# A change to a kernel

A Trainium2 kernel in raw Bass. Each change is traced through the code before it is run; then its result is given, and at the end why.

## The inputs

From the reference program:

~~~python
D_MODEL = 1024
BATCH = 1
SEQ = 1024
DEPTH = 1
PLE_DIM = 256
EPS = 1e-6
HG_HEADS = 4
HG_DK = 128
HG_DV = 128
HG_WIDTH = HG_HEADS * HG_DK
HG_CHUNK = 64
RET_HEADS = 4
RET_DK = 128
RET_DV = 256
RET_QK_WIDTH = RET_HEADS * RET_DK
RET_V_WIDTH = RET_HEADS * RET_DV
RET_CHUNK = 128
ROPE_BASE = 10000.0
IN_SPLITS = [HG_WIDTH, HG_WIDTH, HG_WIDTH, HG_WIDTH,
             RET_QK_WIDTH, RET_QK_WIDTH, RET_V_WIDTH, RET_V_WIDTH,
             D_MODEL, D_MODEL]
IN_TOTAL = sum(IN_SPLITS)
N_GROUPS = 4
EXPERTS_PER_GROUP = 8
N_EXPERTS = N_GROUPS * EXPERTS_PER_GROUP
TOP_K_IN_GROUP = 2
D_EXPERT = 256
kernel_name = 'hybrid_hgrn2_retention_hmoe_block'
_drawn_inputs = setup_inputs
def setup_inputs(seed: int = 0) -> dict:
    key = jax.random.key(seed)
    ks = jax.random.split(key, 24)
    f32 = jnp.float32
    def nrm(k, shape, fan):
        return jax.random.normal(k, shape, f32) * (fan ** -0.5)
    def gain(k, shape):
        return 1.0 + 0.02 * jax.random.normal(k, shape, f32)
    return {
        'x': jax.random.normal(ks[0], (BATCH, SEQ, D_MODEL), f32),
        'p': jax.random.normal(ks[1], (DEPTH, BATCH, SEQ, PLE_DIM), f32),
        'mix_norm': gain(ks[2], (DEPTH, D_MODEL)),
        'w_in': nrm(ks[3], (DEPTH, D_MODEL, IN_TOTAL), D_MODEL),
        'hg_lb_logits': 0.5 * jax.random.normal(ks[4], (DEPTH + 1, HG_WIDTH), f32),
        'hg_norm': gain(ks[5], (DEPTH, HG_DV)),
        'ret_norm': gain(ks[6], (DEPTH, RET_DV)),
        'w_branch_a': nrm(ks[7], (DEPTH, HG_WIDTH, D_MODEL), HG_WIDTH),
        'w_branch_b': nrm(ks[8], (DEPTH, RET_V_WIDTH, D_MODEL), RET_V_WIDTH),
        'w_out': nrm(ks[9], (DEPTH, D_MODEL, D_MODEL), D_MODEL),
        'ffn_norm': gain(ks[10], (DEPTH, D_MODEL)),
        'w_router_group': nrm(ks[11], (DEPTH, D_MODEL, N_GROUPS), D_MODEL),
        'b_router_group': 0.01 * jax.random.normal(ks[12], (DEPTH, N_GROUPS), f32),
        'w_router_expert': nrm(ks[13], (DEPTH, D_MODEL, N_EXPERTS), D_MODEL),
        'b_router_expert': 0.01 * jax.random.normal(ks[14], (DEPTH, N_EXPERTS), f32),
        'w_expert_gate': nrm(ks[15], (DEPTH, N_EXPERTS, D_MODEL, D_EXPERT), D_MODEL),
        'w_expert_up': nrm(ks[16], (DEPTH, N_EXPERTS, D_MODEL, D_EXPERT), D_MODEL),
        'w_expert_down': nrm(ks[17], (DEPTH, N_EXPERTS, D_EXPERT, D_MODEL), D_EXPERT),
        'ple_norm': gain(ks[18], (DEPTH, D_MODEL)),
        'w_ple_gate': nrm(ks[19], (DEPTH, D_MODEL, D_MODEL), D_MODEL),
        'w_ple_proj': nrm(ks[20], (DEPTH, PLE_DIM, D_MODEL), PLE_DIM),
        'final_norm': gain(ks[21], (D_MODEL,)),
    }
def setup_inputs(seed=0):
    import zlib
    import numpy as np
    out = dict(_drawn_inputs(seed))
    spreads = {}
    factors = {'hg_norm': 10.97,
     'ret_norm': 11.892,
     'b_router_group': 6.343,
     'b_router_expert': 14.468,
     'ple_norm': 64.0,
     'final_norm': 7.563,
     'ffn_norm': 3.167}
    for name, (base, spread) in spreads.items():
        noise = np.random.default_rng([zlib.crc32(name.encode()), seed]).standard_normal(out[name].shape)
        drawn = base * np.exp(spread * noise) if base else spread * noise
        out[name] = __import__('jax').numpy.asarray(drawn.astype(out[name].dtype))
    for name, factor in factors.items():
        out[name] = (out[name] * factor).astype(out[name].dtype)
    return out
~~~

## The kernel

This version passes the check below. Parts that the changes do not touch are left out, as marked.

~~~python
from contextlib import ExitStack
import numpy as np
import concourse.bass as bass
import concourse.mybir as mybir
F32 = mybir.dt.float32
F32R = mybir.dt.float32r
I32 = mybir.dt.int32
ALU = mybir.AluOpType
ACT = mybir.ActivationFunctionType
AX = mybir.AxisListType
P = 128
S = 1024
# ... lines 13 to 126 left out
    def load(self, sp, i, u, src, kt=KT):
# ... lines 128 to 141 left out
def normalised_values(nc, dram, kept):
    W, BLOCKS, QUARTERS = 512, (HI, RV, RV + 512), 4
    KQ = KT // QUARTERS
    with Memory(nc, "vals") as m:
# ... lines 146 to 157 left out
        consts = m.sem("consts")
        summed, mean_ok, rooted, rstd_ok = m.sem("summed"), m.sem("mean_ok"), m.sem("rooted"), m.sem("rstd_ok")
        scaled, turned_ok, hT_hi_ok, hT_lo_ok = m.sem("scaled"), m.sem("turned_ok"), m.sem("hT_hi_ok"), m.sem("hT_lo_ok")
        w_hi_ok, w_lo_ok, full = m.sem("w_hi_ok"), m.sem("w_lo_ok"), m.sem("full")
# ... lines 162 to 173 left out
        def _(sp):
            def load_x(t):
                sp.dma_start(x(t), dram["x"][t * P:(t + 1) * P, :]).then_inc(x_in[t], 16)
            def load_w(b, n):
                if b:
                    sp.wait_ge(w_hi_ok, 4 * (b - 1) + n + 1)
                src = dram["w_in"].rearrange("(k p) c -> p k c", p=P)[:, quarter(n), BLOCKS[b]:BLOCKS[b] + W]
                sp.dma_start(w_raw[:, b % 2, quarter(n), :], src).then_inc(w_in[n], 16)
            load_x(0)
            sp.dma_start(gain_row[:], dram["mix_norm_row"].to_broadcast([P, D])).then_inc(consts, 16)
            sp.dma_start(ident[:], dram["ident"]).then_inc(consts, 16)
            load_w(0, 0)
            load_x(1)
            for n in range(1, QUARTERS):
                load_w(0, n)
            for t in range(2, TT):
                load_x(t)
            for n in range(QUARTERS):
                load_w(1, n)
# ... lines 193 to 196 left out
            for n in range(QUARTERS):
                load_w(2, n)
# ... lines 199 to 251 left out
        def _(dve):
            def weights(b, n):
                dve.wait_ge(w_hi_ok, 4 * b + n + 1)
                raw = w_raw[:, b % 2, quarter(n), :]
                nc.vector.tensor_tensor(w_lo[:, b % 2, quarter(n), :], raw, w_hi[:, b % 2, quarter(n), :].bitcast(F32),
                                        ALU.subtract).then_inc(w_lo_ok, 1)
# ... lines 258 to 278 left out
            dve.wait_ge(consts, 32)
# ... lines 280 to 304 left out
        def _(pe):
# ... lines 306 to 313 left out
            def products(b, t, halfway=None):
                g = group(b, t)
                store_before(pe, g)
                for k in range(KT):
# ... lines 318 to 321 left out
                    if k % KQ == 0 and t == 0:
                        pe.wait_ge(w_lo_ok, 4 * b + k // KQ + 1)
# ... lines 324 to 329 left out
            pe.wait_ge(consts, 32)
# ... lines 331 to 351 left out
def hgrn_heads(nc, dram, kept):
# ... lines 353 to 355 left out
    with Memory(nc, "hgrn") as m:
# ... lines 357 to 371 left out
        consts, bound_d, bound, zeroed = m.sem("consts"), m.sem("bound_d"), m.sem("bound"), m.sem("zeroed")
# ... lines 373 to 402 left out
        def _(sp):
            sp.dma_start(masks[:], dram["hg_masks"]).then_inc(consts, 16)
            sp.dma_start(logits[:], dram["hg_lb_logits"]).then_inc(consts, 16)
# ... lines 406 to 468 left out
        def _(dve):
# ... lines 470 to 472 left out
            dve.wait_ge(consts, 32)
# ... lines 474 to 646 left out
                keys(i, 0)
                keys(i, 1)
                next_piece(early + 6)
                updates(i, 0)
                updates(i, 1)
                next_piece(early + 7)
                output(i, 0)
                output(i, 1)
def exchange_halves(sp, raw, swapped, copied, swap_ok, i):
    H = P // 2
    sp.wait_ge(copied, 2 * i + 2)
    sp.dma_start(swapped[0:H], raw[H:P]).then_inc(swap_ok, 16)
    sp.dma_start(swapped[H:P], raw[0:H]).then_inc(swap_ok, 16)
def retention_heads(nc, dram, kept):
    NC = TT
    with Memory(nc, "reten") as m:
        SUMS = TT // RET_HEADS
        sq = m.sb("sq", [P, 2, HALF])
        mean, root, rstd = m.sb("mean", [P, TT, HEADS - 1]), m.sb("root", [P, TT, HEADS - 1]), kept["rstd"]
        raw, swapped, copied, swap_ok = kept["raw"], kept["swapped"], kept["copied"], kept["swap_ok"]
        rot = m.sb("rot", [P, 2, S])
        q_in = m.sb("q_in", [P, S])
        k_tok = m.sb("k_tok", [P, NC, P])
        scores = m.sb("scores", [P, NC, P])
        state = m.sb("state", [P, NC, RET_DV])
        cos, sin = m.sb("cos", [P, S]), m.sb("sin", [P, S])
        intra = m.sb("intra", [P, RET_HEADS, P])
        inter = m.sb("inter", [P, RET_HEADS, P])
        to_state = m.sb("to_state", [P, RET_HEADS])
        decay = m.sb("decay", [P, RET_HEADS])
        sums = kept["sums"]
        keys_ps = m.ps("keys", [P, 4, P])
        pairs = m.ps("pairs", [P, 4, P])
        kv = m.ps("kv", [P, 2, RET_DV])
        outs = m.ps("outs", [P, 2, RET_DV])
        consts, zeroed = m.sem("consts"), m.sem("zeroed")
        T_bufs = [Board(nc, kept["start"]).pair(f"T_buf{n}", 197 + 2 * n, [P, HALF]) for n in range(4)]
        T_sum, T_hi_ok, T_lo_ok, T_out = m.sem("T_sum"), m.sem("T_hi_ok"), m.sem("T_lo_ok"), [m.sem(f"T_out{n}") for n in range(4)]
        projected = m.sem("projected")
        parts, rot_ok, q_in_ok = m.sem("parts"), m.sem("rot_ok"), m.sem("q_in_ok")
        k_turned, k_tok_ok = m.sem("k_turned"), m.sem("k_tok_ok")
        paired, scored = m.sem("paired"), m.sem("scored")
        kv_ok, state_ok = m.sem("kv_ok"), m.sem("state_ok")
        out_ok, out_stored = m.sem("out_ok"), m.sem("out_stored")
        squared, reduced = m.sem("squared"), m.sem("reduced")
        means, rooted, rstd_ok = m.sem("means"), m.sem("rooted"), kept["rstd_ok"]
        ring = Ring(nc, m, KT, P, projected, slots=kept["weight_slots"], asked=kept["asked"]["reten"],
                    split=kept["reten_split"])
        values, ident = kept["values"], kept["ident"]
        w_in = dram["w_in"].rearrange("(k p) c -> p k c", p=P)
        SU = NC - 1
        block = m.block()
        def outs_of(g):
            return keys_ps[:].rearrange("p a b -> p (a b)").rearrange("p (u v) -> p u v", u=2) if g % 2 else outs[:]
        def parts_of(i):
            parts = [(values[:, t, 0:HG_W], mean[:, t, 0:HG_HEADS], HG_DV) for t in range(SUMS * i, SUMS * i + SUMS)]
            if i:
                col = HG_W + (i - 1) * RET_DV
                parts += [(values[:, 2 * g:2 * g + 2, col:col + RET_DV], mean[:, 2 * g:2 * g + 2, HG_HEADS + i - 1], RET_DV)
                          for g in range(4)]
            return parts
        def T_high(act, i, n):
            at, buf, out = {1: (3, 2, 48 * i), 2: (5, 2, 48 * i + 16), 4: (7, 2, 48 * i + 32), 3: (10, 1, 32 * i + 16)}[n]
            act.wait_ge(T_sum, 10 * i + at)
            if out:
                act.wait_ge(T_out[buf], out)
            if n != 3 and (n != 1 or i):
                act.wait_ge(T_lo_ok, 4 * i + T_ORDER.index(n))
            nc.scalar.copy(T_bufs[buf][1][:], T_bufs[T_AT[n]][0][:]).then_inc(T_hi_ok, 1)
        def T_store(sp, i, n):
            nth, hi_at, lo_at = T_ORDER.index(n), (1 if n == 3 else 2), T_AT[n]
            for part, buf, ready in ((0, hi_at, T_hi_ok), (1, lo_at, T_lo_ok)):
                sp.wait_ge(ready, 4 * i + nth + 1)
                sp.dma_start(dram["quarter_sums"][n - 1, part, :, i, :], T_bufs[buf][1][:].bitcast(F32)).then_inc(T_out[buf], 16)
        T_ORDER = (1, 2, 4, 3)
        T_AT = {1: 0, 2: 1, 4: 3, 3: 0}
        def parts_before(i):
            return sum(len(parts_of(n)) for n in range(i))
        @block.sync
        def _(sp):
# ... lines 727 to 732 stand in the diff
                    exchange_halves(sp, raw, swapped, copied, swap_ok, i)
                if i + 2 == RET_HEADS:
                    ring.load(sp, i + 1, 0, w_in[:, :, HGATE:HGATE + P])
                    ring.load(sp, i + 1, 1, w_in[:, :, HGATE + P:HGATE + 2 * P])
                if i + 2 < RET_HEADS:
                    ring.load(sp, i + 1, 0, w_in[:, :, RQ + (i + 2) * RET_DK:RQ + (i + 3) * RET_DK])
# ... lines 739 to 745 stand in the diff
            for buf, stores in enumerate((2, 2, 3, 1)):
                sp.wait_ge(T_out[buf], 16 * stores * RET_HEADS)
        @block.scalar
        def _(act):
            def copies(i, u):
                act.wait_ge(rot_ok, 2 * i)
# ... lines 752 to 763 stand in the diff
                    if n == parts_before(i) + SUMS:
                        act.wait_ge(out_stored, 4 * i)
                    to = sq[:, n % 2, :]
                    nc.scalar.activation(to if len(src.shape) == 2 else to.rearrange("p (t c) -> p t c", t=2), src,
                                         ACT.Square).then_inc(squared, 1)
                keys(0)
# ... lines 770 to 777 stand in the diff
                        if i + 2 <= RET_HEADS:
                            ring.split_hi(act, i + 1, u)
                    else:
                        act.wait_ge(kept["asked"]["gate"][u], 16)
# ... lines 782 to 788 stand in the diff
                    nc.scalar.activation(root[:], mean[:], ACT.Sqrt).then_inc(rooted, 1)
                for g in range(4):
                    act.wait_ge(out_ok, 4 * i + g + 1)
                    nc.scalar.copy(values[:, 2 * g:2 * g + 2, HG_W + i * RET_DV:HG_W + (i + 1) * RET_DV],
                                   outs_of(g)).then_inc(out_stored, 1)
            for i in range(RET_HEADS):
                head(i)
        @block.vector
# ... lines 797 to 803 stand in the diff
                nc.vector.tensor_tensor(rot[:], raw[:], bc(cos[:], 1, 2), ALU.mult).then_inc(parts, 1)
            def by_sin(i):
                dve.wait_ge(swap_ok, 32 * i + 32)
                nc.vector.tensor_tensor(swapped[:], swapped[:], bc(sin[:], 1, 2), ALU.mult).then_inc(parts, 1)
# ... lines 808 to 815 stand in the diff
                    nc.vector.tensor_tensor(scores[:, 4 * half:4 * half + 4, :], pairs[:],
                                            intra[:, i:i + 1, :].to_broadcast([P, 4, P]), ALU.mult).then_inc(scored, 1)
                def states(g):
                    dve.wait_ge(kv_ok, 4 * i + g + 1)
                    for c in range(2 * g, min(2 * g + 2, SU)):
                        if c:
                            dve.wait_ge(state_ok, SU * i + c)
                        nc.vector.scalar_tensor_tensor(out=state[:, c + 1, :], in0=state[:, c, :],
                                                       scalar=decay[:, i:i + 1], in1=kv[:, c % 2, :],
                                                       op0=ALU.mult, op1=ALU.add).then_inc(state_ok, 1)
                def T_make(n, out, *terms):
                    out = T_bufs[out][0][:]
                    (a, b, op), rest = terms[0], terms[1:]
                    to.link(nc.vector.tensor_tensor(out, a, b, op))
                    for b, op in rest:
                        to.link(nc.vector.tensor_tensor(out, out, b, op))
                    assert to.n == 10 * i + n
                def T_low(n):
                    dve.wait_ge(T_hi_ok, 4 * i + T_ORDER.index(n) + 1)
                    buf = T_AT[n]
                    nc.vector.tensor_tensor(T_bufs[buf][1][:], T_bufs[buf][0][:],
                                            T_bufs[1 if n == 3 else 2][1][:].bitcast(F32), ALU.subtract).then_inc(T_lo_ok, 1)
                def T_begin():
                    if i:
                        dve.wait_ge(T_out[0], 32 * i)
                    T_make(3, 0, (B12[0], B11[0], ALU.subtract), (B12[1], ALU.add), (B11[1], ALU.subtract))
                    if i:
                        dve.wait_ge(T_out[1], 32 * i)
                    T_make(5, 1, (B22[0], T_bufs[0][0][:], ALU.subtract), (B22[1], ALU.add))
                def T_middle():
                    T_low(1)
                    if i:
                        dve.wait_ge(T_out[3], 16 * i)
                    T_make(7, 3, (B21[0], T_bufs[1][0][:], ALU.subtract), (B21[1], ALU.add))
                def T_third():
                    T_low(2)
                    dve.wait_ge(T_out[0], 32 * i + 16)
                    T_make(10, 0, (B22[0], B12[0], ALU.subtract), (B22[1], ALU.add), (B12[1], ALU.subtract))
                def T_end():
                    T_low(4)
                    T_low(3)
                B11, B12, B21, B22 = ([kept[name][:, 4 * k + i, r * HALF:(r + 1) * HALF].bitcast(F32)
                                       for name in ("hT_hi", "hT_lo")] for k in range(2) for r in range(2))
                def reduce():
                    for n, (_, sums_at, width) in enumerate(parts_of(i), parts_before(i)):
# ... lines 861 to 866 stand in the diff
                nc.vector.tensor_tensor(q_in[:].rearrange("p (n c) -> p n c", c=P),
                                        rot[:, 0, :].rearrange("p (n c) -> p n c", c=P),
                                        inter[:, i:i + 1, :].to_broadcast([P, NC, P]), ALU.mult).then_inc(q_in_ok, 1)
                reduce()
                score(0)
# ... lines 872 to 889 stand in the diff
                    by_cos(i + 1)
                states(2)
                if i + 1 < RET_HEADS:
                    ring.split_lo(dve, i + 1, 1)
                states(3)
                if i + 1 < RET_HEADS:
                    by_sin(i + 1)
                else:
                    for u in range(2):
                        dve.wait_ge(kept["gate_split"][0], u + 1)
                        nc.vector.tensor_tensor(ring.lo[:, u], ring.raw[:, u], ring.hi[:, u].bitcast(F32),
                                                ALU.subtract).then_inc(kept["gate_split"][1], 1)
                    dve.wait_ge(rooted, 1)
                    nc.vector.reciprocal(rstd[:, :, 0:HEADS - 1], root[:]).then_inc(rstd_ok, 1)
            for i in range(RET_HEADS):
                head(i)
        @block.tensor
        def _(pe):
            def project(i, u, halves=(0, 1)):
                if 0 in halves:
                    pe.wait_ge(copied, 2 if i == 1 else 2 * i - 1 + u)
                project_block(nc, pe, ring, kept, i - 1, u, sums[:, u], projected, halves)
            def chunk(t, c):
                return t[:, c * P:(c + 1) * P]
            def v_of(i, c):
                return values[:, c, HG_W + i * RET_DV:HG_W + (i + 1) * RET_DV]
            def head(i):
                def keys(half):
                    pe.wait_ge(rot_ok, 2 * i + 2)
                    if half:
                        pe.wait_ge(k_tok_ok, 2 * i + half)
                    elif i:
                        pe.wait_ge(out_stored, 4 * i)
                    for j in range(4):
                        mm = nc.tensor.transpose(keys_ps[:, j, :], chunk(rot[:, 1, :], 4 * half + j), ident[:])
                    mm.then_inc(k_turned, 1)
                def pair(half):
                    if half or i:
                        pe.wait_ge(scored, 2 * i + half)
                    for j in range(4):
                        c = 4 * half + j
                        mm = nc.tensor.matmul(pairs[:, j, :], chunk(rot[:, 1, :], c), chunk(rot[:, 0, :], c),
                                              start=True, stop=True)
                    mm.then_inc(paired, 1)
                def updates(g):
                    if g:
                        pe.wait_ge(state_ok, SU * i + 2 * g)
                    else:
                        pe.wait_ge(k_tok_ok, 2 * i + 2)
                        if i:
                            pe.wait_ge(state_ok, SU * i)
                    for c in range(2 * g, min(2 * g + 2, SU)):
                        mm = nc.tensor.matmul(kv[:, c % 2, :], k_tok[:, c, :], v_of(i, c), start=True, stop=True)
                    mm.then_inc(kv_ok, 1)
                def output(g):
                    if g >= 2 or (i and g == 0):
                        pe.wait_ge(out_stored, 4 * i + g - 1)
                    pe.wait_ge(scored, 2 * i + g // 2 + 1)
                    pe.wait_ge(q_in_ok, i + 1)
                    pe.wait_ge(state_ok, SU * i + 2 * g + 1)
                    for c in range(2 * g, 2 * g + 2):
                        nc.tensor.matmul(outs_of(g)[:, c % 2, :], scores[:, c, :], v_of(i, c), start=True, stop=False)
                        mm = nc.tensor.matmul(outs_of(g)[:, c % 2, :], chunk(q_in[:], c), state[:, c, :],
                                              start=False, stop=True)
                    mm.then_inc(out_ok, 1)
                if i == 0:
                    project(1, 0)
                    project(1, 1, (0,))
                else:
                    project(i + 1, 0, (0,))
                keys(0)
                pair(0)
                if i:
                    project(i + 1, 0, (1,))
                keys(1)
                pair(1)
                if i:
                    project(i + 1, 1, (0,))
                updates(0)
                project(i + 1, 1, (1,))
# ... lines 970 to 979 left out
def gate_heads(nc, dram, kept):
# ... lines 981 to 985 left out
    with Memory(nc, "gate") as m:
# ... lines 987 to 1003 left out
        consts = m.sem("consts")
# ... lines 1005 to 1010 left out
        w_sums, w_hi_ok, w_lo_ok = m.sem("w_sums"), m.sem("w_hi_ok"), m.sem("w_lo_ok")
# ... lines 1012 to 1049 left out
        def _(sp):
            sp.dma_start(hg_gain[:], dram["hg_norm"]).then_inc(consts, 16)
            sp.dma_start(ret_gain[:], dram["ret_norm"]).then_inc(consts, 16)
# ... lines 1053 to 1055 left out
            def load(p):
                for u, col in enumerate(couple_cols(p)):
                    if p:
                        sp.wait_ge(w_lo_ok, PARTS * (p - 1) + 6 + u)
# ... lines 1060 to 1073 left out
            sp.wait_ge(w_lo_ok, last + 6)
            sp.dma_start(ring.raw[:, 0, 0:4], dram["w_a"].rearrange("(k p) c -> p k c", p=P)[:, :, 0:P]).then_inc(merge_asked[0], 16)
            sp.wait_ge(w_lo_ok, last + 7)
# ... lines 1077 to 1161 left out
        def _(dve):
# ... lines 1163 to 1195 left out
            def low(p, i):
                g = PARTS * p + i
                dve.wait_ge(w_hi_ok, g + 1)
                V.tensor_tensor(slot(ring.lo, g), weight_part(i), slot(ring.hi, g).bitcast(F32), ALU.subtract).then_inc(w_lo_ok, 1)
# ... lines 1200 to 1217 left out
            dve.wait_ge(consts, 32)
# ... lines 1219 to 1279 left out
        def _(pe):
# ... lines 1281 to 1287 left out
            def product(p, i):
                g = PARTS * p + i
                pe.wait_ge(w_lo_ok, g + 1)
# ... lines 1291 to 1365 left out
def second_part(nc, dram, kept, out):
# ... lines 1367 to 1372 left out
    with Memory(nc, "two") as m:
# ... lines 1374 to 1385 left out
        w_loaded, (w_hi_ok, w_lo_ok) = kept["merge_asked"], kept["merge_split"]
# ... lines 1387 to 1436 left out
        consts, late_consts = m.sem("consts"), m.sem("late_consts")
# ... lines 1438 to 1516 left out
        def further(eng, n, before, body, after=None):
# ... lines 1518 to 1526 left out
        def _(dve):
# ... lines 1528 to 1532 left out
            def w_split(c, n):
                dve.wait_ge(w_hi_ok, 2 * c + n + 1)
                V.tensor_tensor(part_of(w_lo, c, n), part_of(w_raw, c, n), part_of(w_hi, c, n).bitcast(F32),
                                ALU.subtract).then_inc(w_lo_ok, 1)
# ... lines 1537 to 1660 left out
            dve.wait_ge(consts, 16 * 4)
# ... lines 1662 to 1869 left out
            def first_rstd(t):
                dve.wait_ge(summed3, t + 1)
                V.tensor_scalar(stat[:, 1, t:t + 1], stat[:, 0, t:t + 1], EPS, None, ALU.add).then_inc(mean3, 1)
                dve.wait_ge(rooted3, t + 1)
                V.reciprocal(stat[:, 3, t:t + 1], stat[:, 2, t:t + 1]).then_inc(rstd3, 1)
            def mix(t):
                u = t % 2
                if t < LEAD:
                    dve.wait_ge(proj_kept, LEAD)
                else:
                    dve.wait_ge(proj_mm, t + 1)
                for half in range(2):
                    cols = slice(half * HALF, (half + 1) * HALF)
                    products = kept_product(t)[:, cols] if t < LEAD else banks[:, 4 + 2 * u + half, :]
                    dve.wait_ge(gate_ok, 2 * t + half + 1)
                    V.tensor_tensor(gate[:, cols], products, gate[:, cols], ALU.mult).then_inc(mixed, 1)
                    dve.wait_ge(mixed, 4 * t + 2 * half + 1)
                    V.tensor_tensor(x2[:, t, cols], x2[:, t, cols], gate[:, cols], ALU.add).then_inc(mixed, 1)
            def last_mix():
                t, u = TT - 1, (TT - 1) % 2
                dve.wait_ge(proj_mm, t + 1)
                dve.wait_ge(stored[u], 16 * (t // 2))
                for n, (cols, _, bank, c) in enumerate(LAST_PARTS):
                    width = cols.stop - cols.start
                    dve.wait_ge(gate_ok, 2 * t + n + 1)
                    V.tensor_tensor(gate[:, cols], banks[:, bank, c:c + width], gate[:, cols], ALU.mult).then_inc(mixed, 1)
                    dve.wait_ge(mixed, 4 * t + 2 * n + 1)
                    V.tensor_tensor(x2[:, t, cols], x2[:, t, cols], gate[:, cols], ALU.add).then_inc(mixed, 1)
                    dve.wait_ge(mixed, 4 * t + 2 * n + 2)
                    V.tensor_tensor(res[:, u, cols], x2[:, t, cols], out_gain[:, cols], ALU.mult).then_inc(last_gain, 1)
                    if n == 1:
                        dve.wait_ge(summed4, 2 * t + 2)
                        V.tensor_scalar(stat[:, 4, t:t + 1], stat[:, 4, t:t + 1], stat[:, 5, t:t + 1], EPS,
                                        ALU.add, ALU.add).then_inc(last_part, 1)
                dve.wait_ge(summed4, 2 * t + 3)
                dve.wait_ge(last_part, 1)
                V.tensor_tensor(stat[:, 6, t:t + 1], stat[:, 4, t:t + 1], stat[:, 0, t:t + 1], ALU.add).then_inc(mean4, 1)
                dve.wait_ge(rooted4, t + 1)
                V.reciprocal(stat[:, 5, t:t + 1], stat[:, 7, t:t + 1]).then_inc(rstd4, 1)
                dve.wait_ge(rstd4, t + 1)
                dve.wait_ge(last_gain, 1)
                V.tensor_scalar(res[:, u, 0:HALF], res[:, u, 0:HALF], stat[:, 5, t:t + 1], None, ALU.mult).then_inc(res_ok, 1)
            def back(t):
                u = t % 2
                dve.wait_ge(summed4, 2 * t + 2)
                V.tensor_scalar(stat[:, 6, t:t + 1], stat[:, 4, t:t + 1], stat[:, 5, t:t + 1], EPS,
                                ALU.add, ALU.add).then_inc(mean4, 1)
                dve.wait_ge(rooted4, t + 1)
                V.reciprocal(stat[:, 4, t:t + 1], stat[:, 7, t:t + 1]).then_inc(rstd4, 1)
                dve.wait_ge(rstd4, t + 1)
                if t >= 2:
                    dve.wait_ge(stored[u], 16 * (t // 2))
                V.scalar_tensor_tensor(out=res[:, u, :], in0=x2[:, t, :], scalar=stat[:, 4, t:t + 1], in1=out_gain[:],
                                       op0=ALU.mult, op1=ALU.mult).then_inc(res_ok, 1)
            for n in range(3, FINALS):
                for k in range(2):
                    f_split(n, k)
            add_experts(0)
            low(0)
            add_experts(1)
            first_rstd(0)
            dve.wait_ge(out_gain_in, 16)
            for t in range(TT):
                if t + 1 < TT:
                    low(t + 1)
                    first_rstd(t + 1)
                if t == TT - 1:
                    last_mix()
                    continue
                mix(t)
                if t + 2 < TT:
                    add_experts(t + 2)
                back(t)
        @block.sync
        def _(sp):
            def load_sig(c):
                sp.wait_ge(sig_out, 16 * c + 16)
                for n in range(2):
                    sp.dma_start(sig[:, n].rearrange("p (h b) -> p h b", h=2), dram["sigs"][c, :, 2 * n:2 * n + 2, :]
                                 ).then_inc(sig_in[n], 16)
# ... lines 1950 to 1955 stand in the diff
            sp.dma_start(wo_raw[0][:], w_out[:, :, 0:256]).then_inc(wo_in[0], 16)
            for tile, name in ((iota, "iota"), (desc, "desc"), (ids, "pair_ids"), (ple_gain, "ple_norm")):
                sp.dma_start(tile[:], dram[name]).then_inc(consts, 16)
# ... lines 1959 to 1967 stand in the diff
            for t in range(TT):
                sp.dma_start(x2[:, t, :], dram["x"][t * P:(t + 1) * P, :]).then_inc(x_in[t], 16)
            for n in (1, 2):
                c, width = wo_cols[n]
                sp.dma_start(wo_raw[n][:], w_out[:, :, c:c + width]).then_inc(wo_in[n], 16)
            with nc.allow_non_contiguous_dma("router weights have 4 and 32 columns"):
                sp.dma_start(gain_col[:], dram["ffn_norm_col"]).then_inc(late_consts, 16)
                sp.dma_start(w_r[:, :, 0:G], dram["w_rg"].rearrange("(k p) c -> p k c", p=P)).then_inc(late_consts, 16)
                sp.dma_start(w_r[:, :, G:R], dram["w_re"].rearrange("(k p) c -> p k c", p=P)).then_inc(late_consts, 16)
                sp.dma_start(bias[:, 0:G], dram["b_rg"].to_broadcast([P, G])).then_inc(late_consts, 16)
                sp.dma_start(bias[:, G:R], dram["b_re"].to_broadcast([P, E])).then_inc(late_consts, 16)
            sp.dma_start(earlier[:], dram["earlier"]).then_inc(late_consts, 16)
            sp.dma_start(ones[:], dram["ones"]).then_inc(late_consts, 16)
            sp.dma_start(gain_row[:], dram["ffn_norm"].to_broadcast([P, D])).then_inc(late_consts, 16)
            sp.wait_ge(out_full, 4)
            chunks.load(sp, dram, 0)
            chunks.load(sp, dram, 1)
            sp.wait_ge(out_full, 8)
            chunks.load(sp, dram, 2)
            chunks.load(sp, dram, 3)
            sp.wait_ge(out_full, 16)
            for n in (4, 5):
                chunks.load(sp, dram, n)
            sp.wait_ge(routed, TT)
            for u in range(2):
                sp.wait_ge(rows_out[u], 16 * TT // 2)
            chunks.load(sp, dram, 6)
            sp.wait_ge(slots_ok, 1)
            sp.wait_ge(slots_mm, 2)
            for e in range(2):
                sp.wait_ge(gathered[e], 16)
            for n in (7, 8, 9, 10):
                chunks.load(sp, dram, n)
            for n in range(SLOTS, CHUNKS + FINALS):
                chunks.load(sp, dram, n)
            more_tiles = further_tiles(sp)
            def spill(j):
                sp.wait_ge(chunks.used, CHUNKS + j)
                e = sp.value_load(owner_i[0:1, bass.ds(j, 1)], min_val=0, max_val=EXPERTS - 1)
                src = dram["w_e"][0:CHUNKS * P, :].rearrange("(e c p) n -> e p c n", p=P, c=3)[bass.ds(e, 1)].rearrange(
                    "o p c n -> p (o c) n")
                for c in range(3):
                    sp.dma_start(chunks.raw(93 + c)[:], src[:, c, :]).then_inc(o["w_in"], 16)
            sp.wait_ge(chunks.used, CHUNKS)
            further(sp, more_tiles, lambda: sp.wait_ge(over_placed, marks["owners"]), spill, lambda: sp.wait_ge(results_ok, 1))
            scatter_waits(sp)
            for t in range(TT + 2):
                if t < TT:
                    u = t % 2
                    if t >= 2:
                        sp.wait_ge(added, added_by(t - 2))
                    for k in range(2):
                        sp.dma_start(r[:, u, k, :], dram["results"][k * S + t * P:k * S + (t + 1) * P, :]).then_inc(
                            rows_first if t == 0 and k == 0 else rows_in[u], 16)
                if t == 1:
                    sp.dma_start(out_gain[:], dram["final_norm"].to_broadcast([P, D])).then_inc(out_gain_in, 16)
                if t >= 2:
                    v = t - 2
                    cols = slice(0, HALF if v == TT - 1 else D)
                    sp.wait_ge(res_ok, v + 1)
                    sp.dma_start(out[v * P:(v + 1) * P, cols], res[:, v % 2, cols]).then_inc(stored[v % 2], 16)
            for u in range(2):
                sp.wait_ge(stored[u], 16 * TT // 2)
            sp.wait_ge(last_stored, 16)
        @block.scalar
        def _(act):
            A = nc.scalar
            def y_split(k):
                A.copy(y_hi[:, k, :].rearrange("p (a b) -> p a b", b=P), y_block(y_raw, k)).then_inc(y_hi_ok, 1)
            def w_split(c, n):
                act.wait_ge(w_loaded[n], 16 * c + 16)
                if c >= 2 or (n and c):
                    act.wait_ge(multiplied, products(c - 1, 1, 1) if n else products(c - 2, 0, 1))
                A.copy(part_of(w_hi, c, n), part_of(w_raw, c, n)).then_inc(w_hi_ok, 1)
            w_split(0, 1)
            for k in range(SPLIT_Y, KA + KB):
                y_split(k)
            act.wait_ge(last_sum, 1)
            A.activation(kept["staged"][:, 2:4], kept["sums"][:, 1], ACT.Sigmoid).then_inc(last_sig, 1)
            for c in range(last):
# ... lines 2048 to 2053 left out
            act.wait_ge(w_lo_ok, 2 * KT)
# ... lines 2055 to 2307 left out
        def _(pe):
            def tile(c):
                for n, (j0, kt) in enumerate(((0, KA), (KA, KB))):
# ... lines 2311 to 2314 left out
                    pe.wait_ge(w_lo_ok, 2 * c + n + 1)
# ... lines 2316 to 2695 left out
~~~

## The check

Each version is built for the chip and then run in the instruction-level simulator with its race detector on. The run must end, and the outputs must be finite and agree with the reference within bounds. A version can fail by a data race, a semaphore race, a deadlock, NaN or inf, wrong values, a read of memory that it has not written, or a refusal by the build. The simulator fills memory that was never written with NaN and refuses most reads of bytes that still belong to an earlier tile.

## Change 1, to the kernel above

~~~diff
--- before.py
+++ after.py
@@ -727,6 +727,8 @@
             for tile, name in ((cos, "cos"), (sin, "sin"), (intra, "ret_intra"), (inter, "ret_inter"),
                                (to_state, "ret_to_state"), (decay, "ret_decay")):
                 sp.dma_start(tile[:], dram[name]).then_inc(consts, 16)
+            T_store(sp, 0, 1)
+            T_store(sp, 0, 2)
             def head(i):
                 if i:
                     sp.wait_ge(rot_ok, 2 * i)
@@ -739,7 +741,7 @@
                     ring.load(sp, i + 1, 1, w_in[:, :, RK + (i + 2) * RET_DK:RK + (i + 3) * RET_DK])
                 if i + 1 == RET_HEADS:
                     ring.ask(sp, 2 * RET_HEADS, first_weights(dram, "gate"), kept["asked"]["gate"])
-                for n in T_ORDER:
+                for n in T_ORDER if i else T_ORDER[2:]:
                     T_store(sp, i, n)
             for i in range(RET_HEADS):
                 head(i)
@@ -752,12 +754,15 @@
                 act.wait_ge(swap_ok, 32 * i)
                 act.wait_ge(projected, 2 * i + u - 1)
                 nc.scalar.copy(raw[:, u, :], sums[:, u].rearrange("p a b -> p (a b)")).then_inc(copied, 1)
-            act.wait_ge(consts, 16 * 6)
             def head(i):
                 def keys(half):
                     act.wait_ge(k_turned, 2 * i + half + 1)
                     nc.scalar.activation(k_tok[:, 4 * half:4 * half + 4, :], keys_ps[:], ACT.Copy,
                                          scale=to_state[:, i:i + 1]).then_inc(k_tok_ok, 1)
+                if i == 0:
+                    T_high(act, i, 1)
+                    T_high(act, i, 2)
+                    act.wait_ge(consts, 16 * 6)
                 for n, (src, _, _) in enumerate(parts_of(i), parts_before(i)):
                     if n >= 2:
                         act.wait_ge(reduced, n - 1)
@@ -770,8 +775,6 @@
                 if i:
                     T_high(act, i, 1)
                 keys(1)
-                if i == 0:
-                    T_high(act, i, 1)
                 for u in range(2):
                     if i + 1 < RET_HEADS:
                         copies(i + 1, u)
@@ -782,7 +785,7 @@
                         act.wait_ge(projected, 2 * RET_HEADS - 1 + u)
                         nc.scalar.copy(ring.hi[:, u], ring.raw[:, u]).then_inc(kept["gate_split"][0], 1)
                     if u == 0:
-                        for n in (2, 4, 3):
+                        for n in (2, 4, 3) if i else (4, 3):
                             T_high(act, i, n)
                 if i + 1 == RET_HEADS:
                     act.wait_ge(means, 2)
@@ -797,7 +800,6 @@
         def _(dve):
             to = Steps(dve, T_sum)
             nc.vector.memset(state[:, 0, :], 0.0).then_inc(zeroed, 1)
-            dve.wait_ge(consts, 16 * 6)
             dve.wait_ge(zeroed, 1)
             def by_cos(i):
                 dve.wait_ge(copied, 2 * i + 2)
@@ -808,8 +810,6 @@
                 dve.wait_ge(parts, 2 * i + 2)
                 for u in range(2):
                     nc.vector.tensor_tensor(rot[:, u, :], rot[:, u, :], swapped[:, u, :], ALU.add).then_inc(rot_ok, 1)
-            by_cos(0)
-            by_sin(0)
             def head(i):
                 def score(half):
                     dve.wait_ge(paired, 2 * i + half + 1)
@@ -861,6 +861,12 @@
                         dve.wait_ge(squared, n + 1)
                         nc.vector.reduce_sum(sums_at, sq[:, n % 2, :].rearrange("p (h c) -> p h c", c=width),
                                              AX.X).then_inc(reduced, 1)
+                if i == 0:
+                    T_begin()
+                    T_middle()
+                    dve.wait_ge(consts, 16 * 6)
+                    by_cos(0)
+                    by_sin(0)
                 if i:
                     dve.wait_ge(out_ok, 4 * i)
                 dve.wait_ge(rot_ok, 2 * i + 1)
@@ -872,18 +878,20 @@
                 if i:
                     T_begin()
                 score(1)
-                if i == 0:
-                    T_begin()
                 if i + 1 == RET_HEADS:
                     dve.wait_ge(reduced, parts_before(RET_HEADS))
                     for cols, width in ((slice(0, HG_HEADS), HG_DV), (slice(HG_HEADS, HEADS - 1), RET_DV)):
                         nc.vector.tensor_scalar(mean[:, :, cols], mean[:, :, cols], 1.0 / width, EPS,
                                                 ALU.mult, ALU.add).then_inc(means, 1)
-                T_middle()
+                if i:
+                    T_middle()
                 if i + 1 < RET_HEADS:
                     ring.split_lo(dve, i + 1, 0)
-                T_third()
+                if i:
+                    T_third()
                 states(0)
+                if i == 0:
+                    T_third()
                 T_end()
                 states(1)
                 if i + 1 < RET_HEADS:
@@ -1950,6 +1958,9 @@
             def load_w(c, n):
                 sp.dma_start(part_of(w_raw, c, n), w_ab[n][:, :, c * P:(c + 1) * P]).then_inc(w_loaded[n], 16)
             load_sig(0)
+            load_w(1, 0)
+            sp.wait_ge(w_lo_ok, 2)
+            load_w(1, 1)
             sp.wait_ge(last_sig, 1)
             sp.dma_start(dram["sigs"][KT - 1], kept["staged"]).then_inc(sig_out, 16)
             w_out = dram["w_out"].rearrange("(k p) c -> p k c", p=P)
@@ -1959,9 +1970,9 @@
             for c in range(1, KT):
                 if c >= 2:
                     sp.wait_ge(w_lo_ok, 2 * c - 3)
-                load_w(c, 0)
-                sp.wait_ge(w_lo_ok, 2 * c)
-                load_w(c, 1)
+                    load_w(c, 0)
+                    sp.wait_ge(w_lo_ok, 2 * c)
+                    load_w(c, 1)
                 sp.wait_ge(merged_ok, c)
                 load_sig(c)
             sp.wait_ge(multiplied, products(last, 1, 1))
~~~

### Trace

1. The diff, hunk by hunk.
 - retention SP: `T_store(sp, 0, 1)` and `T_store(sp, 0, 2)` are added before `head(0)`. They touch T_bufs 2, 0, 2, 1, T_hi_ok, T_lo_ok, T_out and `quarter_sums`.
 - SP `head`: for i = 0 the store loop becomes `T_ORDER[2:]`, that is (4, 3).
 - ACT: the consts wait moves into `head(0)`, behind the new `T_high(act, 0, 1)` and `T_high(act, 0, 2)`.
 - ACT: `T_high(0, 1)` after `keys(1)` is removed.
 - ACT: the u == 0 list for i = 0 shrinks to (4, 3).
 - DVE: the consts wait, `by_cos(0)` and `by_sin(0)` leave the preamble.
 - DVE: in `head(0)`, T_begin, T_middle, the consts wait, `by_cos(0)` and `by_sin(0)` come first.
 - DVE: for i = 0, T_begin and T_middle leave their later places, and T_third moves from before `states(0)` to after it.
 - second_part SP: `load_w(1, 0)`, a wait `w_lo_ok >= 2` and `load_w(1, 1)` move ahead of the `last_sig` wait; the loop loads only for c >= 2.

2. Does the DVE's count in `to` still hold? `T_make` asserts `to.n == 10 * i + n`. For i = 0 the order of makes is still 3, 5, 7, 10; for i = 1 it is 13, 15, 17, 20. The asserts hold.

3. Does the constants' move expose a read before the load? On ACT, `T_high` reads only T_bufs, and the first printed use of a constant, `scale=to_state[:, i:i + 1]` in `keys`, comes after `act.wait_ge(consts, 16 * 6)`. On DVE, T_begin and T_middle read `hT_hi`, `hT_lo` and T_bufs; `cos` and `sin` are first read in `by_cos(0)` and `by_sin(0)`, after the wait. The six loads precede the added stores on SP, so 96 arrives. Closed.

4. The start of the T chain, by value. DVE makes buffer 0 (T_sum 3) and buffer 1 (T_sum 5). ACT `T_high(0, 1)`: entry (3, 2, 0), so it waits T_sum >= 3, has no T_out wait, and has no T_lo_ok wait since n is 1 and i is 0; it writes buffer 2 through `T_bufs[2][1]` and T_hi_ok becomes 1. SP, in `T_store(0, 1)`, passes `T_hi_ok >= 1` and stores buffer 2: T_out[2] = 16. DVE `T_low(1)` waits T_hi_ok >= 1 and gives T_lo_ok 1; SP stores buffer 0. ACT `T_high(0, 2)`: entry (5, 2, 16); T_sum >= 5, T_out[2] >= 16 and T_lo_ok >= 1 are met, so T_hi_ok becomes 2. DVE's `T_make(7, 3, ...)` gives T_sum 7. No stall so far.

5. SP continues with `T_store(0, 2)`. Part 0 waits `T_hi_ok >= 0 + 1 + 1 = 2`, met, and stores buffer 2: T_out[2] = 32. Part 1 does `sp.wait_ge(T_lo_ok, 2)`. Which instruction makes T_lo_ok 2? The only increments are in `T_low`: `T_low(1)` in T_middle (done), `T_low(2)` in T_third, `T_low(4)` and `T_low(3)` in T_end. So SP stands before `head(0)` until DVE reaches T_third of head 0.

6. What is behind that wait on SP? In `head(0)`: `if i + 2 < RET_HEADS` holds (2 < 4), so `ring.load(sp, 1, 0, w_in[..RQ + 2 * RET_DK..])` and `ring.load(sp, 1, 1, ...RK...)` follow. These are the weights of head 2. Before the change they were issued ahead of every T_store. The ring's index 0, head 1's weights, is handed in through `asked=kept["asked"]["reten"]` and `split=kept["reten_split"]`, and PE uses `i - 1` in `project_block`, so index 0 serves head 1 and index 1 serves head 2. Index 1 is loaded nowhere else in the printed code.

7. What stands before T_third on DVE in head 0? In order: T_begin, T_middle, consts, `by_cos(0)`, `by_sin(0)`, the rotations, q_in, `reduce()`, `score(0)`, `score(1)`, then
   `if i + 1 < RET_HEADS: ring.split_lo(dve, i + 1, 0)`
   `if i: T_third()`
   `states(0)`
   `if i == 0: T_third()`.
 With i = 0 the DVE meets `ring.split_lo(dve, 1, 0)` before T_third. It subtracts the rounded copy from the raw weight of index 1, as the inlined gate form shows: `ring.lo[:, u], ring.raw[:, u], ring.hi[:, u].bitcast(F32)`.

8. Can `split_lo(1, 0)` go on without the load? Its partner on ACT is `ring.split_hi(act, i + 1, u)`, called in head 0 with (1, 0) because `i + 2 <= RET_HEADS`. The bodies of these Ring methods are left out. By their use, the high copy is taken from the raw slot that `ring.load(sp, 1, 0)` fills, and the gate's counterpart prints that pair of waits: ACT waits `kept["asked"]["gate"][u]` >= 16, and DVE waits `kept["gate_split"][0]` >= u + 1. The data dependence requires load, then hi, then lo; without those waits the split would use the wrong weights.

9. The cycle, then, is: SP waits T_lo_ok >= 2 in `T_store(0, 2)`; that needs DVE `T_low(2)`; DVE is held at `split_lo(1, 0)`; that needs ACT `split_hi(1, 0)`; that needs the DMA of `ring.load(sp, 1, 0)`, which SP has not issued. ACT gets that far: the waits of `copies(1, 0)`, rot_ok >= 2, swap_ok >= 32 and projected >= 1, concern earlier work; head 0's swap needs no SP instruction here, since SP's exchange stands under `if i`. Could the SP pass its wait? The Bass streams run each engine's instructions in their own order, and a semaphore wait at the head of SP holds all that follows on that queue. Nothing opens the cycle on any schedule.

10. Was the old order free of it? There, SP `head(0)` issued both loads and then stored n = 1, 2, 4, 3, so DVE could pass `split_lo(1, 0)` before T_low(2). The change of SP order is what closes the loop; moving T_third after `states(0)` only lengthens it.

11. Remaining place: second_part. `load_w(1, 0)` waited on no w_lo_ok value before either, and its c = 1 partner keeps `w_lo_ok >= 2`. ACT's `w_split(0, 1)` precedes the `last_sig` activation; DVE's opening order there is left out. The loop for c = 1 keeps `merged_ok >= 1` and `load_sig(1)`. No certain fault appears, and the run stops earlier in any case.

12. Weighing: the T chain's early start, the constants and the counts are sound. The circular wait SP, DVE, ACT, SP in retention head 0 occurs on every schedule and precedes any output. The sole unprinted link is the Ring's wait for its own load, which the data flow demands. The forecast is a deadlock.

Verdict before the run: it deadlocks (chance of passing: 4 in 100).

### Result

The version deadlocked.

~~~text
DeadlockException: Deadlock detected!
simulate(): machine quiescent with 20 timeline(s) still parked — deadlock:
  Core 0: ACT waits for SP, SP waits for DVE, DVE waits for ACT.
  The program has branches, so an instruction said to be still to come may never run.
  Core 0: ACT is stuck at I-3100 (EventSemaphore, just before kernel.py:137): mix_reten_asked0 (Sem102) is 
~~~

## Trying a fix

Step 9 found this cycle. The message has ACT stuck on `mix_reten_asked0` (its value is cut), likely inside `split_hi(1, 0)`. `T_store(sp, 0, 2)` can be put behind head 0's two `ring.load` calls; `T_store(sp, 0, 1)` may stay early, since `T_high(0, 2)` needs its 16.

~~~diff
--- before.py
+++ after.py
@@ -729,5 +729,4 @@
                 sp.dma_start(tile[:], dram[name]).then_inc(consts, 16)
             T_store(sp, 0, 1)
-            T_store(sp, 0, 2)
             def head(i):
                 if i:
@@ -742,5 +741,5 @@
                 if i + 1 == RET_HEADS:
                     ring.ask(sp, 2 * RET_HEADS, first_weights(dram, "gate"), kept["asked"]["gate"])
-                for n in T_ORDER if i else T_ORDER[2:]:
+                for n in T_ORDER if i else T_ORDER[1:]:
                     T_store(sp, i, n)
             for i in range(RET_HEADS):
~~~

`T_store(sp, 0, 1)` needs only T_hi_ok 1 and T_lo_ok 1, both made before `split_lo(1, 0)`. SP then issues the loads, and stores 2, 4, 3 follow in the old order with unchanged counts. The remaining risk is in `second_part`: its early `w_lo_ok >= 2` wait now precedes the `consts` loads, and the order in which DVE meets that count is left out. A pass is somewhat likelier than not. Chance of passing: 66 in 100.

The patched version passed the check.

The pass confirms that, in the simulator, SP reaches head 0's two loads once `T_store(sp, 0, 2)` stands behind them. The patched version was not run on a chip. The patch cures the fault. It gives up only the early issue of that one store; `T_store(sp, 0, 1)` and `T_high(act, 0, 2)` stay early, and the moved constants waits stay where change 1 put them. The `second_part` risk rested on left-out DVE lines and brought no failure.

## Why change 1 failed

The deciding rule is program order: each engine's waits hold the instructions behind them in its own stream, as the kernel's separate engine streams show. Before the change, SP issued both head-2 loads ahead of any `T_store`, so no wait on `T_lo_ok` stood before them. The cycle does not depend on timing, so a chip would hang too (not run).

The trace in hindsight. The forecast was right, and by the real cause. Steps 5 to 9 decided it, and they hold. Step 8 rested on the left-out Ring bodies and inferred their waits from the gate's printed form; the message bears out ACT's wait for its load. Step 12 is wrong to call that wait the sole unprinted link: the wait of `split_lo(1, 0)` for `split_hi(1, 0)` is left out too, and the message's "DVE waits for ACT" agrees with it. The pass bears out step 3, which had closed its question, and settles step 11's doubt for the simulator: the moved constants waits and the early `load_w(1, 0)` and `load_w(1, 1)` stay in the patched version unchanged.

To carry over. When a wait on another engine's work moves ahead of other instructions in an engine's stream, list what that other engine must still do before the awaited increment, and check that none of it needs, directly or through a third engine, an instruction now behind the wait.
